# A change to a kernel

A Trainium2 kernel in Tile. Each change is traced through the code before it is run; then its result is given, and at the end why.

## The inputs

From the reference program:

~~~python
D_MODEL = 1024
BATCH = 1
SEQ = 512
DEPTH = 1
HEAD_DIM = 64
N_ATT_HEADS = 12
ATT_WIDTH = N_ATT_HEADS * HEAD_DIM
DILATED_PATTERNS = ((128, 1), (512, 4), (2048, 16))
ATT_BLOCK = 128
SSM_EXPAND = 2
SSM_INNER = SSM_EXPAND * D_MODEL
SSM_HEAD_DIM = 64
SSM_HEADS = SSM_INNER // SSM_HEAD_DIM
SSM_GROUPS = 8
SSM_STATE = 128
SSM_CONV = 4
SSM_CHUNK = 128
CONV_DIM = SSM_INNER + 2 * SSM_GROUPS * SSM_STATE
FFN_HIDDEN = 4 * D_MODEL
N_BRANCHES = 2
IN_SPLITS = (ATT_WIDTH, ATT_WIDTH, ATT_WIDTH, SSM_INNER, CONV_DIM, SSM_HEADS, N_BRANCHES * D_MODEL)
IN_PROJ_WIDTH = sum(IN_SPLITS)
RMS_EPS = 1e-6
D_MIX = D_MODEL
D_CONV = D_MIX // 2
D_RET = D_MIX - D_CONV
N_RET_HEADS = 4
RET_HEAD_DIM = D_RET // N_RET_HEADS
CONV_WIDTH = 31
CHUNK = 128
D_FF = ((8 * D_MODEL // 3 + 255) // 256) * 256
D_PLE = 256
ROPE_BASE = 10000.0
EPS = 1e-6
D_IN = 2 * D_CONV + 4 * D_RET
_drawn_inputs = setup_inputs
def setup_inputs(seed=0):
    out = dict(first_inputs(seed))
    for name, value in second_inputs(seed + 1).items():
        if name != "x":
            out[name + "_2"] = value
    return out
def setup_inputs(seed=0):
    import zlib
    import numpy as np
    out = dict(_drawn_inputs(seed))
    spreads = {}
    factors = {'b_gate': 8.0,
     'mix_pre_norm_2': 6.559,
     'conv_dw_b_2': 22.25,
     'conv_ln_w_2': 46.185,
     'conv_ln_b_2': 46.036,
     'mix_post_norm_2': 33.197,
     'ffn_pre_norm_2': 41.984,
     'ffn_post_norm_2': 174.815,
     'ple_post_norm_2': 200.0}
    for name, (base, spread) in spreads.items():
        noise = np.random.default_rng([zlib.crc32(name.encode()), seed]).standard_normal(out[name].shape)
        drawn = base * np.exp(spread * noise) if base else spread * noise
        out[name] = __import__('jax').numpy.asarray(drawn.astype(out[name].dtype))
    for name, factor in factors.items():
        out[name] = (out[name] * factor).astype(out[name].dtype)
    return out
~~~

## The kernel

This version passes the check below. Parts that the changes do not touch are left out, as marked.

~~~python
from contextlib import ExitStack
from types import SimpleNamespace
import concourse.bass as bass
import concourse.tile as tile
from concourse import mybir
from concourse._compat import with_exitstack
F32 = mybir.dt.float32
F32R = mybir.dt.float32r
AF = mybir.ActivationFunctionType
ALU = mybir.AluOpType
PSUM = bass.MemoryType.PSUM
P = 128
S = 512
D = 1024
NT = S // P
KD = D // P
EPS = 1e-6
Q0, K0, V0, Z0 = 0, 768, 1536, 2304
XBC0, B0, C0, DT0, G0 = 4352, 6400, 7424, 8448, 8480
N_HEADS = 12
GROUPS = 8
RET_SCALE = 128.0 ** -0.5
CONV2 = 31
D_FF2 = 2816
def alibi():
    def pow2(m):
        start = 2.0 ** (-8.0 / m)
        return [start ** (i + 1) for i in range(m)]
    return pow2(8) + pow2(16)[0::2][:4]
# ... lines 30 to 47 left out
    half = 64
# ... lines 49 to 59 left out
RET_CD = [(1.0 - 2.0 ** (-5.0 - h)) ** 128 for h in range(4)]
# ... lines 61 to 69 left out
):
    nc = tc.nc
    act, dve, pool, pe, dma = nc.scalar, nc.vector, nc.gpsimd, nc.tensor, nc.sync
    const = ctx.enter_context(tc.tile_pool(name="const", bufs=1))
    wp = ctx.enter_context(tc.tile_pool(name="wp", bufs=1))
    wrp = ctx.enter_context(tc.tile_pool(name="wrp", bufs=2))
    wsp = ctx.enter_context(tc.tile_pool(name="wsp", bufs=6))
    nbp = ctx.enter_context(tc.tile_pool(name="nbp", bufs=2))
    smp = ctx.enter_context(tc.tile_pool(name="smp", bufs=4))
    psp = ctx.enter_context(tc.tile_pool(name="psp", bufs=8, space=PSUM))
    def ps_tile(name):
        return psp.tile([P, 512], F32, tag="ps", name=name)
    def dump(name, ap):
        if dbg is not None and name in dbg:
            nc.sync.dma_start(dbg[name], ap)
    N = SimpleNamespace(extra=None, slots=0, pools=0)
    state = SimpleNamespace(clock=0.0, inside=False)
    L_SSD = (4.0, 7.0, 8.0, 7.0)
    L_ATT = (3.0, 5.0, 1.5, 3.0)
    tasks = []
    def cost(us):
        state.clock += us
    def run_stage(t):
        state.inside = True
        try:
            lat = next(t.gen)
            t.ready = state.clock + lat if lat >= 0 else t.ready - lat
        except StopIteration:
            t.done = True
            tasks.remove(t)
        state.inside = False
    def poll():
        if state.inside:
            return
        for t in list(tasks):
            while not t.done and t.ready <= state.clock and (t.after is None or t.after.done):
                run_stage(t)
    def side(gen, delay=0.0, after=None):
        t = SimpleNamespace(gen=gen, ready=state.clock + delay, done=False, after=after)
        tasks.append(t)
        return t
    def require(*ts):
        for t in ts:
            while not t.done:
                live = [q for q in tasks if q.after is None or q.after.done]
                nxt = min(live, key=lambda q: q.ready)
                state.clock = max(state.clock, nxt.ready)
                run_stage(nxt)
    def free_size(ap):
        n = 1
        for d in ap.shape[1:]:
            n *= d
        return n
    def mm(o, lhsT, rhs, start, stop):
        n, m = free_size(o), free_size(lhsT)
        if lhsT.dtype == F32R:
            cost(max(n, 256) / 2400.0)
        else:
            cost(max(4 * n, 256) / 2400.0 * (0.55 if m <= 64 else 1.0))
        pe.matmul(o, lhsT=lhsT, rhs=rhs, start=start, stop=stop)
    def tr(o, i, idn):
        cost(0.109)
        pe.transpose(o, i, idn)
    c0_sb = const.tile([P, 3 * P + 32 + P + 16], F32, name="c0_sb")
    dma.dma_start(c0_sb[:, 0:P], c0[:, 0:P])
    ident = c0_sb[:, 0:P]
    triu = c0_sb[:, P:2 * P]
    ones = c0_sb[:, 2 * P:3 * P]
    sel = const.tile([64, 32], F32R, name="sel")
    ones_r = const.tile([P, P], F32R, name="ones_r")
# ... lines 140 to 142 left out
    neghalf = const.tile([P, 1], F32, name="neghalf")
    dve.memset(neghalf, -0.5)
    eps_c = const.tile([P, 1], F32, name="eps_c")
    dve.memset(eps_c, EPS)
    def bcast_rows(v, n):
        return bass.AP(v.tensor, v.offset, [[0, P], [1, n]])
    def norm_vec(v, name):
        t = nbp.tile([P, D], F32, tag="nb", name=name)
        dma.dma_start(t, bcast_rows(v, D))
        return t
    def slot(name):
        N.slots += 1
        if N.extra is not None and N.slots % 8 >= 6:
            return N.extra.tile([P, 2, 1024], F32R, tag="wx", name=name)
        return wsp.tile([P, 2, 1024], F32R, tag="ws", name=name)
    lo_eng = {"e": dve}
    def split_weights(dst_hi, dst_lo, src):
        act.copy(dst_hi, src)
        lo_eng["e"].tensor_sub(dst_lo, src, dst_hi)
    def lo_on_pool(load):
        def f():
            lo_eng["e"] = pool
            r = load()
            lo_eng["e"] = dve
            return r
        return f
    def load_fm(pieces, nk, name):
        raw = wrp.tile([P, 2048], F32, tag="wr", name=f"{name}r")
# ... lines 171 to 176 left out
        slots = []
# ... lines 178 to 183 left out
    def load_tm(pieces, nk, per, name):
        raw = wrp.tile([P, 2048], F32, tag="wr", name=f"{name}r")
        width = sum(n for _, n in pieces)
        rv = raw[:, :nk * width].rearrange("p (k c) -> p k c", k=nk)
        c = 0
        for src, n in pieces:
            dma.dma_start(rv[:, :, c:c + n], src.rearrange("(k p) c -> p k c", p=P))
            c += n
        res = []
        for k in range(0, nk, per):
            m = min(per, nk - k)
            s = slot(f"{name}s{k}")
            v = s[:, :, :m * width].rearrange("p h (k c) -> p h k c", k=m)
            split_weights(v[:, 0], v[:, 1], rv[:, k:k + m, :])
            for j in range(m):
                res.append((v[:, 0, j, :], v[:, 1, j, :]))
        return res
    def fm_mm(ps, w, xf, ks, first=True, last=True, n0=0, n1=S):
        n = len(ks)
        for i, (kw, kx) in enumerate(ks):
            hi, lo = xf(kx, 0)[:, n0:n1], xf(kx, 1)[:, n0:n1]
            mm(ps[:, n0:n1], lhsT=w[:, 0, kw, :], rhs=hi, start=first and i == 0, stop=False)
            mm(ps[:, n0:n1], lhsT=w[:, 0, kw, :], rhs=lo, start=False, stop=False)
            mm(ps[:, n0:n1], lhsT=w[:, 1, kw, :], rhs=hi, start=False, stop=last and i == n - 1)
            poll()
    def tm_mm(ps, ws, xf, t, kx0=0, first=True, last=True):
        n = len(ws)
        for i, (hi, lo) in enumerate(ws):
            xh = xf(kx0 + i, 0)[:, t * P:(t + 1) * P]
            xl = xf(kx0 + i, 1)[:, t * P:(t + 1) * P]
            mm(ps, lhsT=xh, rhs=hi, start=first and i == 0, stop=False)
            mm(ps, lhsT=xh, rhs=lo, start=False, stop=False)
            mm(ps, lhsT=xl, rhs=hi, start=False, stop=last and i == n - 1)
            poll()
    def split_fm(dst, src):
        act.copy(dst[:, 0], src)
        dve.tensor_sub(dst[:, 1], src, dst[:, 0])
    units = []
    def unit(load, compute):
        units.append((load, compute))
    def step(fn):
        units.append((None, lambda _: fn()))
    AHEAD = 2
# ... lines 227 to 242 left out
    def rstd_of(parts, name):
        v = smp.tile([P, 1], F32, tag="ms", name=f"{name}v")
        if len(parts) == 2:
            dve.tensor_scalar(v, parts[0], parts[1], EPS, op0=ALU.add, op1=ALU.add)
        else:
            dve.tensor_scalar(v, parts[0], 1.0, EPS, op0=ALU.mult, op1=ALU.add)
        r = smp.tile([P, 1], F32, tag="rstd", name=f"{name}r")
        pool.tensor_tensor(r, v, neghalf, op=ALU.pow)
        return r
    def square_sum(src, junk, name):
        ss = smp.tile([P, 1], F32, tag="ss", name=f"{name}ss", bufs=8)
        act.activation(junk, src, AF.Square, scale=1.0 / 32.0, accum_out=ss)
        return ss
    def to_fm(src, u, t, name):
        for hf in range(2):
            ps = ps_tile(f"{name}{hf}")
            pv = ps.rearrange("p (k c) -> p k c", k=4)
            for k in range(4):
                tr(pv[:, k, :], src[:, (hf * 4 + k) * P:(hf * 4 + k + 1) * P], ident)
            sl = slice(hf * 4, hf * 4 + 4)
            act.copy(u[:, 0, sl, t * P:(t + 1) * P], pv)
            dve.tensor_sub(u[:, 1, sl, t * P:(t + 1) * P], pv, u[:, 0, sl, t * P:(t + 1) * P])
    def u_acc(u):
        return lambda k, hl: u[:, hl, k, :]
    up = ctx.enter_context(tc.tile_pool(name="up", bufs=1))
    spill = ctx.enter_context(tc.tile_pool(name="spill", bufs=1, space=bass.MemoryType.DRAM))
    wi = w_in[0]
    KK8 = [(k, k) for k in range(8)]
    held = {}
    def next_u(name):
        return up.tile([P, 2, KD, S], F32R, tag="U", name=name)
    def pools(stack, *specs):
        for name, bufs, *rest in specs:
            kw = {"side": rest[0]} if rest else {}
            N.pools += 1
            setattr(N, name, stack.enter_context(tc.tile_pool(name=f"{name}_{N.pools}", bufs=bufs, **kw)))
    def ld(w, c, n, r0=0, nk=8, name=""):
        return lambda: load_fm([(w[r0:r0 + nk * P, c:c + n], n)], nk, name)
    def ld2(a, b, name):
        return lambda: load_fm([a, b], 8, name)
    x_v = x[0].rearrange("(t p) d -> t p d", p=P)
    U = next_u("U1")
    XU = u_acc(U)
    u_ready = {}
    def norm_into(src, tmp, wb, u, t, name):
        ss = square_sum(src, tmp, name)
        r = rstd_of([ss], name)
        dve.scalar_tensor_tensor(tmp, src, r[:, 0:1], wb, op0=ALU.mult, op1=ALU.mult)
        yield 3.0
        to_fm(tmp, u, t, name)
    convT = const.tile([P, P], F32, name="convT")
    vecT = const.tile([P, 76], F32, name="vecT")
    dwT = const.tile([P, 124], F32, name="dwT")
    dskip = const.tile([P, 16], F32, name="dskip")
    dtb = const.tile([P, 32], F32, name="dtb")
    ea = const.tile([P, 32], F32, name="ea")
    vlds = ExitStack()
    vld = vlds.enter_context(tc.tile_pool(name="vld", bufs=1, side="right"))
    sv = SimpleNamespace()
    def load_vectors():
        dma.dma_start(c0_sb[:, P:], c0[:, P:])
        r0 = vld.tile([P, P], F32, name="r0")
        dma.dma_start(r0, conv_w[0].rearrange("t (b p) -> (t b) p", p=P))
        r1 = vld.tile([76, P], F32, name="r1")
# ... lines 307 to 311 left out
        r2 = vld.tile([124, P], F32, name="r2")
        dma.dma_start(r2, conv_dw_w_2[0].rearrange("t (b p) -> (t b) p", p=P))
        dcol = vld.tile([32, 1], F32, name="dcol")
# ... lines 315 to 317 left out
        sv.r0, sv.r1, sv.r2, sv.dcol = r0, r1, r2, dcol
    def small_vectors():
        r0, r1, r2, dcol = sv.r0, sv.r1, sv.r2, sv.dcol
# ... lines 321 to 325 left out
        dm = vld.tile([32, 16], F32, name="dm")
# ... lines 327 to 336 left out
    x0p = x0s.enter_context(tc.tile_pool(name="x0", bufs=4, side="right"))
    wb0 = nbp.tile([P, D], F32, tag="nb", name="wb_mix")
    xts = [x0p.tile([P, D], F32, tag="xt", name=f"x0_{t}") for t in range(NT)]
    dma.dma_start(xts[0], x_v[0])
    dma.dma_start(wb0, bcast_rows(norm_mix_pre_w, D))
    def first_norm(t):
        xn = x0p.tile([P, D], F32, tag="xn", name=f"xn_{t}", bufs=2)
        u_ready["U1", t] = side(norm_into(xts[t], xn, wb0, U, t, f"n0_{t}"))
    ph1 = ExitStack()
    dtp = ph1.enter_context(tc.tile_pool(name="dtp", bufs=1))
    acs = dtp.tile([P, NT, 32], F32, name="acs")
    dt_sb = dtp.tile([P, NT, 32], F32, name="dt_sb")
    wd = dtp.tile([P, NT, 32], F32, name="wd")
    etot = dtp.tile([P, NT, 32], F32, name="etot")
    A2 = dtp.tile([64, S], F32R, name="A2")
    att_dram = [spill.tile([P, S], F32, name=f"attd{m}") for m in range(KD)]
    gs_dram = [spill.tile([P, S], F32, name=f"gsd{m}") for m in range(KD)]
    att = ExitStack()
    ap_ = att.enter_context(tc.tile_pool(name="ap", bufs=1))
    qkp = att.enter_context(tc.tile_pool(name="qkp", bufs=2))
    scp = att.enter_context(tc.tile_pool(name="scp", bufs=2))
    c1_sb = ap_.tile([P, 2 * 896], F32, name="c1_sb")
    vT = ap_.tile([P, NT, 768], F32, name="vT")
    dtraw = ap_.tile([P, NT, 32], F32, name="dtraw")
    def dt_math():
        n = [P, NT, 32]
        def tmp(name):
            return ap_.tile(n, F32, name=name)
# ... lines 365 to 376 left out
        la = ap_.tile([P, NT, 2, 32], F32, name="la")
# ... lines 378 to 381 left out
        ps = ps_tile("dtps")
        pv = ps[:, 0:128].rearrange("p (c h) -> p c h", c=NT)
        pt = ps[:, 128:256].rearrange("p (c h) -> p c h", c=NT)
# ... lines 385 to 394 left out
        ah = ap_.tile([64, S], F32R, name="ah")
# ... lines 396 to 411 left out
    def v_compute1(ws):
        for t in range(NT):
            ps = ps_tile(f"v1_{t}")
            tm_mm(ps[:, 0:288], ws, XU, t)
            act.copy(vT[:, t, 512:768], ps[:, 0:256])
            dve.tensor_copy(dtraw[:, t, :], ps[:, 256:288])
        held["dt"] = side(dt_math())
    def load_v0():
        r = load_tm([(wi[0:512, V0:V0 + 512], 512)], 4, 2, "wv0")
        dma.dma_start(xts[1], x_v[1])
        r += load_tm([(wi[512:1024, V0:V0 + 512], 512)], 4, 2, "wv1")
        dma.dma_start(xts[2], x_v[2])
        dma.dma_start(xts[3], x_v[3])
        load_vectors()
        dma.dma_start(c1_sb, c1)
        return r
    def load_v1():
        r = []
        for j, (k0, nk) in enumerate(((0, 3), (3, 3), (6, 2))):
            rows = wi[k0 * P:(k0 + nk) * P]
            r += load_tm([(rows[:, V0 + 512:V0 + 768], 256), (rows[:, DT0:DT0 + 32], 32)], nk, nk, f"wv2{j}")
        return r
    unit(load_v0, v_compute0)
    unit(load_v1, v_compute1)
    AO = []
    slopes = alibi()
    OFF = [0, 128, 384, 768]
    def attention(qs, kk, kl, pr):
        ps_of = {}
        scs = []
        for e in range(2):
            h = 2 * pr + e
            G = scp.tile([P, 896], F32, tag="G", name=f"G{h}", bufs=1)
            dve.scalar_tensor_tensor(G, c1_sb[:, 0:896], -slopes[h], c1_sb[:, 896:1792], op0=ALU.mult, op1=ALU.add)
            sc = scp.tile([P, 1280], F32, tag=f"sc{e}", name=f"sc{h}", bufs=1)
            scs.append(sc)
            mx = smp.tile([P, NT], F32, tag="mx", name=f"mx{h}")
            ls = smp.tile([P, NT], F32, tag="ls", name=f"ls{h}")
# ... lines 450 to 473 left out
        for e in range(2):
# ... lines 475 to 478 left out
            PT = scp.tile([P, 1280], F32, tag=f"PT{e}", name=f"PT{h}", bufs=1)
# ... lines 480 to 495 left out
        ao = N.aop.tile([P, 2, S], F32R, tag="ao", name=f"ao{pr}")
        split_fm(ao, po)
        AO.append(ao)
    def qk_compute(pr):
        def f(ws):
            qs = [qkp.tile([P, S], F32R, tag=f"qs{e}", name=f"qs{pr}_{e}") for e in range(2)]
            kk = [qkp.tile([P, S], F32R, tag=f"kk{e}", name=f"kk{pr}_{e}") for e in range(2)]
            kl = qkp.tile([P, S], F32R, tag="kl", name=f"kl{pr}")
# ... lines 504 to 517 left out
    for pr in range(6):
        unit(ld2((wi[:, Q0 + pr * P:Q0 + (pr + 1) * P], P), (wi[:, K0 + pr * P:K0 + (pr + 1) * P], P), f"wqk{pr}"),
             qk_compute(pr))
    gt = {}
    def gate_compute(kind, i):
        def f(ws):
            for m in range(2):
# ... lines 525 to 527 left out
                if kind == 0:
                    t = N.gap.tile([P, S], F32, name=f"gt{blk}")
                else:
                    t = N.gp.tile([P, S], F32, tag="cv", name=f"gt{blk}")
# ... lines 532 to 534 left out
                else:
                    dma.dma_start(gs_dram[2 * i + m], t)
        return f
    def att_proj(i):
        def f(ws):
            require(*[held["att", pr] for pr in range(6)])
            for m in range(2):
                ps = ps_tile(f"ap{i}_{m}")
                fm_mm(ps, ws[m], lambda k, hl: AO[k][:, hl, :], [(k, k) for k in range(6)])
                t = gt[2 * i + m]
                dve.tensor_mul(t, ps, t)
                dma.dma_start(att_dram[2 * i + m], t)
        return f
    for i in range(4):
        unit(ld(wi, G0 + 256 * i, 256, name=f"wga{i}"), gate_compute(0, i))
    for i in range(4):
        unit(ld(w_att_proj[0], 256 * i, 256, nk=6, name=f"wap{i}"), att_proj(i))
    ssd = ExitStack()
    grp = ExitStack()
    def open_ssd():
        require(held["dt"])
        att.close()
        pools(ssd, ("yp", 8), ("accp", 1))
        N.ssm_acc = N.accp.tile([P, KD, S], F32, name="ssm_acc")
        pools(grp, ("gp", 2), ("g1", 1))
    step(open_ssd)
    Y = {}
    def conv_block(ps, blk, dst, name):
        acc = N.gp.tile([P, S], F32, tag="cv", name=f"cv{name}")
        act.activation(acc, ps, AF.Identity, scale=convT[:, 96 + blk:97 + blk], bias=conv_bT[:, blk:blk + 1])
        for j in range(1, 4):
            dve.scalar_tensor_tensor(acc[:, j:], ps[:, :S - j], convT[:, (3 - j) * 32 + blk:(3 - j) * 32 + blk + 1],
                                     acc[:, j:], op0=ALU.mult, op1=ALU.add)
        act.activation(dst, acc, AF.Silu)
    def ssd_group(g, xF, Bf, Cf, zs):
        gp, g1 = N.gp, N.g1
        hs = slice(4 * g, 4 * g + 4)
        xd = g1.tile([P, NT, 256], F32, tag="xd", name=f"xd{g}")
        xdd = g1.tile([P, 3, 256], F32, tag="xdd", name=f"xdd{g}")
        for cc in range(2):
            ps = ps_tile(f"xT{g}_{cc}")
            pv = ps.rearrange("p (c f) -> p c f", c=2)
            for c in range(2):
                for b in range(2):
                    tr(pv[:, c, b * P:(b + 1) * P], xF[:, b, (2 * cc + c) * P:(2 * cc + c + 1) * P], ident)
            p4 = ps.rearrange("p (c h q) -> p c h q", c=2, h=4)
            n = [P, 2, 4, 64]
            dve.tensor_tensor(xd[:, 2 * cc:2 * cc + 2].rearrange("p c (h q) -> p c h q", h=4), p4,
                              dt_sb[:, 2 * cc:2 * cc + 2, hs].unsqueeze(3).to_broadcast(n), op=ALU.mult)
            m = 2 - cc
            dve.tensor_tensor(xdd[:, 2 * cc:2 * cc + m].rearrange("p c (h q) -> p c h q", h=4), p4[:, 0:m],
                              wd[:, 2 * cc:2 * cc + m, hs].unsqueeze(3).to_broadcast([P, m, 4, 64]), op=ALU.mult)
        pb = ps_tile(f"bT{g}")
        for c in range(3):
            tr(pb[:, c * P:(c + 1) * P], Bf[:, c * P:(c + 1) * P], ident)
        BT = g1.tile([P, 384], F32, tag="BT", name=f"BT{g}")
        act.copy(BT, pb[:, 0:384])
        pc = ps_tile(f"cb{g}")
        for c in range(NT):
            sl = slice(c * P, (c + 1) * P)
            mm(pc[:, sl], lhsT=Bf[:, sl], rhs=Cf[:, sl], start=True, stop=True)
        cbm = g1.tile([P, NT, P], F32, tag="cbm", name=f"cbm{g}")
        dve.tensor_tensor(cbm, pc.rearrange("p (c l) -> p c l", c=NT), triu.unsqueeze(1).to_broadcast([P, NT, P]),
                          op=ALU.mult)
        def decays(b):
            Ms, Cs = [], []
            for e in range(2):
# ... lines 602 to 604 left out
                dec = gp.tile([P, NT, P], F32, tag="dec", name=f"dec{h}")
# ... lines 606 to 608 left out
                M = gp.tile([P, NT, P], F32, tag=f"M{e}", name=f"M{h}", bufs=1)
                dve.tensor_mul(M, dec, cbm)
                Cp = gp.tile([P, 384], F32, tag=f"Cp{e}", name=f"Cp{h}", bufs=1)
                act.activation(Cp, pr_[:, P:S], AF.Exp)
                pool.tensor_mul(Cp, Cp, Cf[:, P:S])
                Ms.append(M)
                Cs.append(Cp)
            return Ms, Cs
        nxt = decays(0)
        yield L_SSD[0]
        sa = ps_tile(f"sa{g}")
        sb = ps_tile(f"sb{g}")
# ... lines 621 to 623 left out
        pv = g1.tile([P, 3, 4, 64], F32, tag="pv", name=f"pv{g}")
        n = [P, 4, 64]
        act.copy(pv[:, 0], st[0].rearrange("p (h q) -> p h q", h=4))
        for c in (1, 2):
            dve.tensor_tensor(pv[:, c], pv[:, c - 1], etot[:, c, hs].unsqueeze(2).to_broadcast(n), op=ALU.mult)
            dve.tensor_add(pv[:, c], pv[:, c], st[c].rearrange("p (h q) -> p h q", h=4))
        yield L_SSD[1]
        ys = []
        for b in range(2):
# ... lines 633 to 647 left out
            yb = gp.tile([P, S], F32, tag="yb", name=f"yb{blk}")
            dve.scalar_tensor_tensor(yb, xF[:, b, :], dskip[:, blk:blk + 1], py, op0=ALU.mult, op1=ALU.add)
            dve.tensor_mul(yb, yb, zs[:, b, :])
            ys.append(yb)
            yield L_SSD[2] if b == 0 else 0.0
        sq = [gp.tile([P, S], F32, tag=f"sq{b}", name=f"sq{g}_{b}", bufs=1) for b in range(2)]
        for b in range(2):
            act.activation(sq[b], ys[b], AF.Square)
        pool.tensor_add(sq[0], sq[0], sq[1])
        yt = [N.yp.tile([P, 2, S], F32R, tag="y", name=f"y{2 * g + b}") for b in range(2)]
        sr = yt[1]
        split_fm(sr, sq[0])
        yield L_SSD[3]
        pn = ps_tile(f"gn{g}")
        mm(pn, lhsT=ones_r, rhs=sr[:, 0], start=True, stop=False)
# ... lines 663 to 666 left out
        for b in range(2):
            blk = 2 * g + b
            dve.scalar_tensor_tensor(ys[b], ys[b], ssm_wT[:, blk:blk + 1], rst, op0=ALU.mult, op1=ALU.mult)
            split_fm(yt[b], ys[b])
            Y[blk] = yt[b]
    def x_compute(g):
        def f(ws):
            xF = N.gp.tile([P, 2, S], F32, tag="xF", name=f"xF{g}")
            for b in range(2):
                ps = ps_tile(f"px{g}_{b}")
                fm_mm(ps, ws[b], XU, KK8)
                conv_block(ps, 2 * g + b, xF[:, b, :], f"x{g}{b}")
            held["x"] = xF
        return f
    def bc_compute(g):
        def f(ws):
            for j, nm in enumerate("BC"):
                t = N.gp.tile([P, S], F32, tag=nm, name=f"{nm}{g}")
                ps = ps_tile(f"p{nm}{g}")
                fm_mm(ps, ws[j], XU, KK8)
                conv_block(ps, 16 + 8 * j + g, t, f"{nm}{g}")
                held[nm] = t
        return f
    def z_compute(g):
        def f(ws):
            zs = N.gp.tile([P, 2, S], F32, tag="zs", name=f"zs{g}")
            for b in range(2):
                ps = ps_tile(f"pz{g}_{b}")
                fm_mm(ps, ws[b], XU, KK8)
                act.activation(zs[:, b, :], ps, AF.Silu)
            held["ssd", g] = side(ssd_group(g, held["x"], held["B"], held["C"], zs), 0.0, held.get(("ssd", g - 1)))
        return f
    def half_proj(i):
        def f(ws):
            require(*[held["ssd", g] for g in range(4)])
            for m in range(2):
                ps = ps_tile(f"sp{i}_{m}")
                fm_mm(ps, ws[m], lambda k, hl: Y[k][:, hl, :], KK8)
                act.copy(N.ssm_acc[:, 2 * i + m, :], ps)
        return f
    def gs_unit(i):
        unit(ld(wi, G0 + 1024 + 256 * i, 256, name=f"wgs{i}"), gate_compute(1, i))
    for g in range(GROUPS):
        unit(ld(wi, XBC0 + 256 * g, 256, name=f"wx{g}"), x_compute(g))
        unit(ld2((wi[:, B0 + g * P:B0 + (g + 1) * P], P), (wi[:, C0 + g * P:C0 + (g + 1) * P], P), f"wbc{g}"),
             bc_compute(g))
        if g == 4:
            gs_unit(0)
            for i in range(4):
                unit(ld(w_ssm_proj[0], 256 * i, 256, name=f"wsa{i}"), half_proj(i))
        unit(ld(wi, Z0 + 256 * g, 256, name=f"wz{g}"), z_compute(g))
    for i in range(1, 4):
        gs_unit(i)
    gts, outs, mxs, nts = ExitStack(), ExitStack(), ExitStack(), ExitStack()
    def open_mix():
        require(*[held["ssd", g] for g in range(4, 8)])
        grp.close()
        pools(outs, ("extra", 2, "right"))
        N.slots = 0
        pools(mxs, ("mixp", 8, "right"))
        pools(gts, ("gtp", 2))
    step(open_mix)
    MIX = []
    def ssm_proj(i):
        def f(ws):
            for m in range(2):
                b = 2 * i + m
                ga = N.gtp.tile([P, S], F32, tag="ga", name=f"ga{b}")
                dma.dma_start(ga, att_dram[b])
                gs = N.gtp.tile([P, S], F32, tag="gs", name=f"gs{b}")
                dma.dma_start(gs, gs_dram[b])
                ps = ps_tile(f"sq{b}")
                fm_mm(ps, ws[m], lambda k, hl: Y[8 + k][:, hl, :], KK8)
                acc = N.ssm_acc[:, b, :]
                dve.tensor_add(acc, ps, acc)
                dve.tensor_mul(acc, acc, gs)
                dve.tensor_add(acc, acc, ga)
                mx = N.mixp.tile([P, 2, S], F32R, tag="mix", name=f"mix{b}")
                split_fm(mx, acc)
                MIX.append(mx)
        return f
    for i in range(4):
        unit(ld(w_ssm_proj[0], 256 * i, 256, r0=1024, name=f"wsb{i}"), ssm_proj(i))
    H = []
    def open_out():
        gts.close()
        ssd.close()
        ph1.close()
        hp = ctx.enter_context(tc.tile_pool(name="hp", bufs=1))
        for t in range(NT):
            H.append(hp.tile([P, D], F32, name=f"h{t}"))
            dma.dma_start(H[t], x_v[t])
        pools(nts, ("ntp", 2), ("op", 1))
        N.wpost, N.wpre = norm_vec(norm_mix_post_w, "wpost1"), norm_vec(norm_ffn_pre_w, "wpre1")
        N.U = next_u("U2")
    step(open_out)
    def load_half(w, r0, nk, half, name):
        def f():
            r = []
            for k in range(0, nk, 4):
                m = min(4, nk - k)
                rows = w[r0 + k * P:r0 + (k + m) * P]
                r += load_tm([(rows[:, half * 512:(half + 1) * 512], 512)], m, 2, f"{name}_{half}_{k}")
            return r
        return f
    def finish(t, o, ss, wpre, u, name):
        r = rstd_of(ss, f"{name}p{t}")
        dve.scalar_tensor_tensor(H[t], o, r[:, 0:1], H[t], op0=ALU.mult, op1=ALU.add)
        src = H[t]
        if wpre is not None:
            s2 = square_sum(H[t], o, f"{name}q{t}")
            r = rstd_of([s2], f"{name}q{t}")
            dve.scalar_tensor_tensor(o, H[t], r[:, 0:1], wpre, op0=ALU.mult, op1=ALU.mult)
            src = o
        yield LAT_PRE if wpre is not None else LAT_RES
        to_fm(src, u, t, f"{name}f{t}")
    def evac_tm(o, ss, ps, t, half, first, last, name):
        if t not in o:
            o[t] = N.op.tile([P, D], F32, tag=f"o{t}", name=f"{name}o{t}")
        hs = slice(half * 512, (half + 1) * 512)
        sl = o[t][:, hs]
        if last:
            junk = N.ntp.tile([P, 512], F32, tag="junk", name=f"{name}j{half}{t}")
        if first and last:
            ss[t, half] = square_sum(ps, junk, f"{name}{half}{t}")
            dve.tensor_mul(sl, ps, N.wpost[:, hs])
        elif first:
            act.copy(sl, ps)
        else:
            dve.tensor_add(sl, ps, sl)
            if last:
                ss[t, half] = square_sum(sl, junk, f"{name}{half}{t}")
                dve.tensor_mul(sl, sl, N.wpost[:, hs])
    LAT_PRE, LAT_RES = 8.0, 4.0
    TILE_ORDER = ((0, 0), (0, 1), (1, 0), (1, 1), (0, 2), (0, 3), (1, 2), (1, 3))
    def tm_layer(w, slices, xf, key, name, between=None, drop_extra=False):
        o, ss = {}, {}
        last = len(slices) - 1
        def comp(si, half):
            k0, nk = slices[si]
            def f(ws):
                for t in range(NT):
                    ps = ps_tile(f"{name}{si}_{half}_{t}")
                    tm_mm(ps, ws, xf, t, kx0=k0)
                    evac_tm(o, ss, ps, t, half, si == 0, False, name)
            return f
        def comp_last(ws):
            k0, nk = slices[last]
            for half, t in TILE_ORDER:
                ps = ps_tile(f"{name}{last}_{half}_{t}")
                tm_mm(ps, ws[half * nk:(half + 1) * nk], xf, t, kx0=k0)
                evac_tm(o, ss, ps, t, half, last == 0, True, name)
                if half == 1:
                    u_ready[key, t] = side(finish(t, o[t], [ss[t, 0], ss[t, 1]], N.wpre, N.U, name))
        for si, (k0, nk) in enumerate(slices):
            if between is not None:
                between(si)
            loads = [load_half(w, k0 * P, nk, half, f"{name}w{si}") for half in range(2)]
            if si < last:
                for half in range(2):
                    unit(loads[half], comp(si, half))
            else:
                def load_last():
                    r = loads[0]() + loads[1]()
                    if drop_extra:
                        N.extra = None
                    return r
                unit(load_last, comp_last)
    def split_run(slots, key, name):
        xf = u_acc(N.U)
        pss = [ps_tile(f"{name}{m}") for m in range(len(slots))]
        for n0 in (0, 256):
            require(*[u_ready[key, t] for t in range(n0 // P, n0 // P + 2)])
            for m, w in enumerate(slots):
                fm_mm(pss[m], w, xf, KK8, n0=n0, n1=n0 + 256)
        return pss
    tm_layer(w_out[0], [(0, 8)], lambda k, hl: MIX[k][:, hl, :], "U2", "wo")
    ffn = ExitStack()
    R = {}
    def relu_sq(ps, m):
        rt = N.rtp.tile([P, S], F32, tag="rt", name=f"rt{m}")
        act.activation(rt, ps, AF.Relu)
        dve.tensor_mul(rt, rt, ps)
        r = N.rp.tile([P, 2, S], F32R, tag="r", name=f"r{m}")
        split_fm(r, rt)
        R[m] = r
    def open_ffn():
        mxs.close()
        pools(ffn, ("rp", 12), ("rtp", 2))
    def up_first(ws):
        open_ffn()
        for m, ps in enumerate(split_run(ws, "U2", "upf")):
            relu_sq(ps, m)
    def up_compute(i):
        def f(ws):
            for m in range(2):
                ps = ps_tile(f"up{i}_{m}")
                fm_mm(ps, ws[m], u_acc(N.U), KK8)
                relu_sq(ps, 2 * i + m)
        return f
    def up_between(si):
        n = {0: (2, 5), 1: (5, 9), 2: (9, 13), 3: (13, 16)}[si]
        if si == 0:
            unit(lambda: ld(w_up[0], 0, 256, name="wup0")() + ld(w_up[0], 256, 256, name="wup1")(), up_first)
        for i in range(*n):
            unit(ld(w_up[0], 256 * i, 256, name=f"wup{i}"), up_compute(i))
        if si == 3:
            step(next_ffn)
    def next_ffn():
        N.wpost, N.wpre = norm_vec(norm_ffn_post_w, "wpost2"), norm_vec(mix_pre_norm_2, "wpre2")
        N.U = next_u("U3")
    tm_layer(w_down[0], [(8 * s, 8) for s in range(4)], lambda k, hl: R[k][:, hl, :], "U3", "dn", between=up_between,
             drop_extra=True)
    w2 = w_in_2[0]
    b2, b2t = ExitStack(), ExitStack()
    PADC = CONV2 - 1
    YC, YR = {}, {}
    def open_b2():
        ffn.close()
        N.extra = None
        nts.close()
        outs.close()
        pools(b2, ("yrp", 8))
        pools(b2t, ("c2p", 1), ("cvp", 1), ("rqp", 2), ("rt1", 2))
        c2_sb = N.c2p.tile([P, 2052], F32, name="c2_sb")
        dma.dma_start(c2_sb, c2)
        N.COS, N.SIN = c2_sb[:, 0:512], c2_sb[:, 512:1024]
        N.DECT = [c2_sb[:, 1024 + h * P:1024 + (h + 1) * P] for h in range(4)]
        N.QDEC = [c2_sb[:, 1536 + h * P:1536 + (h + 1) * P] for h in range(4)]
        N.KDEC = [c2_sb[:, 2048 + h:2049 + h] for h in range(4)]
        N.u_cv = [N.cvp.tile([P, PADC + S], F32, name=f"ucv{b}") for b in range(4)]
        for b in range(4):
            dve.memset(N.u_cv[b][:, 0:PADC], 0.0)
        N.cacc = [N.cvp.tile([P, S], F32, name=f"cacc{b}") for b in range(4)]
        N.v2 = N.cvp.tile([P, NT, 512], F32, name="v2")
    def glu(b, pa, pb):
        sg = N.rt1.tile([P, S], F32, tag="sg", name=f"sg{b}")
        act.activation(sg, pb, AF.Sigmoid)
        dve.tensor_mul(N.u_cv[b][:, PADC:], pa, sg)
    NPT = 4
    CONV_STEP = 1.0
    def conv_taps():
        u_cv, cacc, rt1 = N.u_cv, N.cacc, N.rt1
        def wcol(k, b):
            return dwT[:, 4 * k + b:4 * k + b + 1]
        for b in range(4):
            if b == 2:
                while "u23" not in held:
                    yield 1.0
            act.activation(cacc[b], u_cv[b][:, PADC:], AF.Identity, scale=wcol(PADC, b), bias=dw_bT[:, b:b + 1])
            accp = rt1.tile([P, S], F32, tag="accp", name=f"accp{b}", bufs=1)
            done = 0
            n_dve = PADC - NPT
            for k in range(n_dve):
                dve.scalar_tensor_tensor(cacc[b], u_cv[b][:, k:k + S], wcol(k, b), cacc[b], op0=ALU.mult, op1=ALU.add)
                if (k + 1) * NPT // n_dve > done:
                    kp = n_dve + done
                    if done == 0:
                        act.activation(accp, u_cv[b][:, kp:kp + S], AF.Identity, scale=wcol(kp, b))
                    else:
                        prod = rt1.tile([P, S], F32, tag="prod", name=f"prod{b}_{kp}", bufs=1)
                        act.activation(prod, u_cv[b][:, kp:kp + S], AF.Identity, scale=wcol(kp, b))
                        pool.tensor_add(accp, accp, prod)
                    done += 1
                yield -CONV_STEP
            pool.tensor_add(cacc[b], cacc[b], accp)
            if b == 1:
                sm = u_cv[0][:, 0:S]
                pool.tensor_add(sm, cacc[0], cacc[1])
            elif b > 1:
                dve.tensor_add(sm, sm, cacc[b])
        yield 2.5
        ps = ps_tile("lnmu")
        mm(ps, lhsT=ones, rhs=sm, start=True, stop=True)
# ... lines 941 to 946 left out
        dve.tensor_add(sq[0], sq[0], sq[2])
        yield 5.5
        ps = ps_tile("lnvar")
        mm(ps, lhsT=ones, rhs=sq[0], start=True, stop=True)
        act.activation(sq[1], ps, AF.Ln, scale=1.0 / 512.0, bias=eps_c[:, 0:1])
        act.activation(sq[1], sq[1], AF.Exp, scale=-0.5)
        for b in range(4):
            dve.tensor_mul(cacc[b], cacc[b], sq[1])
            act.activation(cacc[b], cacc[b], AF.Silu, scale=ln_wT[:, b:b + 1], bias=ln_bT[:, b:b + 1])
            y = N.yrp.tile([P, 2, S], F32R, tag="yr", name=f"yc{b}")
            split_fm(y, cacc[b])
            YC[b] = y
    def u_first(ws):
        pss = split_run(ws, "U3", "u2f")
        open_b2()
        for b in range(2):
            glu(b, pss[b], pss[2 + b])
        held["conv"] = side(conv_taps(), 2.0)
    def u_second(ws):
        pss = []
        for m in range(4):
            ps = ps_tile(f"u2s{m}")
            fm_mm(ps, ws[m], u_acc(N.U), KK8)
            pss.append(ps)
        for b in range(2):
            glu(2 + b, pss[b], pss[2 + b])
        held["u23"] = True
    def ld_u(i):
        return lambda: (ld(w2, 256 * i, 256, name=f"w2a{i}")() + ld(w2, 512 + 256 * i, 256, name=f"w2b{i}")())
    unit(ld_u(0), u_first)
    unit(ld_u(1), u_second)
    def v2_compute(ws):
        for t in range(NT):
            ps = ps_tile(f"v2_{t}")
            tm_mm(ps, ws, u_acc(N.U), t)
            act.copy(N.v2[:, t, :], ps)
    def load_v2():
        return (load_tm([(w2[0:512, 2048:2560], 512)], 4, 2, "w2v0")
                + load_tm([(w2[512:1024, 2048:2560], 512)], 4, 2, "w2v1"))
    unit(lo_on_pool(load_v2), v2_compute)
    def rotary(dst, ps, name):
        tmp = N.rt1.tile([P, S], F32, tag="rtmp", name=f"rtmp{name}", bufs=1)
        act.copy(tmp[0:64], ps[64:128])
        act.copy(tmp[64:128], ps[0:64])
        dve.tensor_mul(dst, ps, N.COS)
        pool.tensor_mul(tmp, tmp, N.SIN)
        dve.tensor_add(dst, dst, tmp)
    def retention(h, q, k, sg):
        rt1 = N.rt1
        v = [N.v2[:, c, h * P:(h + 1) * P] for c in range(NT)]
        pk = ps_tile(f"kT{h}")
        for c in range(3):
            tr(pk[:, c * P:(c + 1) * P], k[:, c * P:(c + 1) * P], ident)
        kT = rt1.tile([P, 384], F32, tag="kT", name=f"kT{h}", bufs=1)
        act.activation(kT, pk[:, 0:384], AF.Identity, scale=N.KDEC[h])
        pss = ps_tile(f"rs{h}")
        for c in range(NT):
            sl = slice(c * P, (c + 1) * P)
            mm(pss[:, sl], lhsT=k[:, sl], rhs=q[:, sl], start=True, stop=True)
        sd = rt1.tile([P, NT, P], F32, tag="sd", name=f"sd{h}", bufs=1)
        dve.tensor_tensor(sd, pss.rearrange("p (c l) -> p c l", c=NT), N.DECT[h].unsqueeze(1).to_broadcast([P, NT, P]),
                          op=ALU.mult)
        qd = rt1.tile([P, 3, P], F32, tag="qd", name=f"qd{h}", bufs=1)
        pool.tensor_tensor(qd, q[:, P:S].rearrange("p (c l) -> p c l", c=3),
                           N.QDEC[h].unsqueeze(1).to_broadcast([P, 3, P]), op=ALU.mult)
        yield 1.5
        pst = ps_tile(f"rst{h}")
        for c in range(3):
            mm(pst[:, c * P:(c + 1) * P], lhsT=kT[:, c * P:(c + 1) * P], rhs=v[c], start=True, stop=True)
        st = rt1.tile([P, 3, P], F32, tag="st", name=f"st{h}", bufs=1)
        act.copy(st[:, 0], pst[:, 0:P])
        for c in (1, 2):
            dve.scalar_tensor_tensor(st[:, c], st[:, c - 1], RET_CD[h], pst[:, c * P:(c + 1) * P], op0=ALU.mult,
                                     op1=ALU.add)
        yield 2.5
        po = ps_tile(f"ro{h}")
        for c in range(NT):
            sl = slice(c * P, (c + 1) * P)
            mm(po[:, sl], lhsT=v[c], rhs=sd[:, c, :], start=True, stop=(c == 0))
            if c:
                mm(po[:, sl], lhsT=st[:, c - 1, :], rhs=qd[:, c - 1, :], start=False, stop=True)
        sq = rt1.tile([P, S], F32, tag="rsq", name=f"rsq{h}", bufs=1)
        act.activation(sq, po, AF.Square)
        ro = rt1.tile([P, S], F32, tag="rof", name=f"rof{h}", bufs=1)
        dve.tensor_mul(ro, po, sg)
        yield 1.5
        pn = ps_tile(f"rn{h}")
        mm(pn, lhsT=ones, rhs=sq, start=True, stop=True)
        act.activation(sq, pn, AF.Ln, scale=1.0 / 128.0, bias=eps_c[:, 0:1])
        act.activation(sq, sq, AF.Exp, scale=-0.5)
        pool.tensor_mul(ro, ro, sq)
        y = N.yrp.tile([P, 2, S], F32R, tag="yr", name=f"yr{h}")
        split_fm(y, ro)
        YR[h] = y
    def start_ret(h):
        held["ret", h] = side(retention(h, held["rq", h], held["rk", h], held["hg", h]), 4.0, held.get(("ret", h - 1)))
    def rqk_compute(h):
        def f(ws):
            q = N.rqp.tile([P, S], F32, tag="rq", name=f"rq{h}")
            k = N.rqp.tile([P, S], F32, tag="rk", name=f"rk{h}")
            for j, dst in enumerate((q, k)):
                ps = ps_tile(f"rqk{h}_{j}")
                fm_mm(ps, ws[j], u_acc(N.U), KK8)
                rotary(dst, ps, f"{h}{j}")
            held["rq", h], held["rk", h] = q, k
            if ("hg", h) in held:
                start_ret(h)
        return f
    def hg_compute(i):
        def f(ws):
            for m in range(2):
                h = 2 * i + m
                ps = ps_tile(f"hg{h}")
                fm_mm(ps, ws[m], u_acc(N.U), KK8)
                sg = N.rqp.tile([P, S], F32, tag="hg", name=f"hg{h}")
                act.activation(sg, ps, AF.Silu)
                held["hg", h] = sg
                if ("rq", h) in held:
                    start_ret(h)
        return f
    for i in range(2):
        unit(lo_on_pool(ld(w2, 2560 + 256 * i, 256, name=f"w2g{i}")), hg_compute(i))
        for h in (2 * i, 2 * i + 1):
            unit(ld2((w2[:, 1024 + h * P:1024 + (h + 1) * P], P), (w2[:, 1536 + h * P:1536 + (h + 1) * P], P),
                     f"w2qk{h}"), rqk_compute(h))
    def open_wo2():
        N.wpost, N.wpre = norm_vec(mix_post_norm_2, "wpost3"), norm_vec(ffn_pre_norm_2, "wpre3")
        N.U = next_u("U4")
    step(open_wo2)
    wo2 = w_out_2[0]
    o4, ss4, pw = {}, {}, {}
    WO2 = [(half, t) for half in range(2) for t in range(NT)]
    def load_wo2(r0):
        def f():
            r = []
            for half in range(2):
                r += load_tm([(wo2[r0:r0 + 512, half * 512:(half + 1) * 512], 512)], 4, 2, f"wo2{r0}_{half}")
            return r
        return f
    def wo2_ret(ws):
        xf = lambda k, hl: YR[k][:, hl, :]
        require(*[held["ret", h] for h in range(3)])
        for half, t in WO2[:6]:
            pw[half, t] = ps_tile(f"wo2_{half}_{t}")
            tm_mm(pw[half, t], ws[4 * half:4 * half + 3], xf, t, last=False)
        require(held["ret", 3])
        for half, t in WO2[:6]:
            tm_mm(pw[half, t], ws[4 * half + 3:4 * half + 4], xf, t, kx0=3, first=False, last=False)
        held["wo2"] = ws
    def wo2_conv(ws):
        require(held["conv"])
        b2t.close()
        pools(b2, ("ntp", 2))
        pools(ctx, ("op", 1, "right"))
        w_ret = held["wo2"]
        for half, t in TILE_ORDER:
            if (half, t) not in pw:
                pw[half, t] = ps_tile(f"wo2_{half}_{t}")
                tm_mm(pw[half, t], w_ret[4 * half:4 * half + 4], lambda k, hl: YR[k][:, hl, :], t, last=False)
            tm_mm(pw[half, t], ws[4 * half:4 * half + 4], lambda k, hl: YC[k][:, hl, :], t, first=False)
            evac_tm(o4, ss4, pw[half, t], t, half, True, True, "wo2")
            if half == 1:
                u_ready["U4", t] = side(finish(t, o4[t], [ss4[t, 0], ss4[t, 1]], N.wpre, N.U, "c"))
    unit(load_wo2(512), wo2_ret)
    unit(load_wo2(0), wo2_conv)
    f2 = ExitStack()
    R2 = {}
    def open_f2():
        b2.close()
        pools(ctx, ("ntp", 2), ("extra", 2))
        N.slots = 0
        pools(f2, ("rp2", 13), ("rtp2", 2))
    def gated(pg, pu, m):
        rt = N.rtp2.tile([P, S], F32, tag="rt2", name=f"rt2_{m}")
        act.activation(rt, pg, AF.Silu)
        dve.tensor_mul(rt, rt, pu)
        r = N.rp2.tile([P, 2, S], F32R, tag="r2", name=f"r2_{m}")
        split_fm(r, rt)
        R2[m] = r
    def ld_gu(m):
        return ld2((w_ffn_gate_2[0][:, m * P:(m + 1) * P], P), (w_ffn_up_2[0][:, m * P:(m + 1) * P], P), f"wgu{m}")
    def gu_first(ws):
        pss = split_run(ws, "U4", "guf")
        open_f2()
        for m in range(2):
            gated(pss[2 * m], pss[2 * m + 1], m)
    def gu_compute(m):
        def f(ws):
            pg = ps_tile(f"gg{m}")
            fm_mm(pg, ws[0], u_acc(N.U), KK8)
            pu = ps_tile(f"gu{m}")
            fm_mm(pu, ws[1], u_acc(N.U), KK8)
            gated(pg, pu, m)
        return f
    def pp_load():
        N.pt = N.rp2.tile([P, NT, 256], F32, tag="r2", name="pt")
        dma.dma_start(N.pt, p_2[0, 0].rearrange("(t p) d -> p t d", p=P))
    def pp_compute(ws):
        pT = []
        for k in range(2):
            ps = ps_tile(f"ppT{k}")
            for t in range(NT):
                tr(ps[:, t * P:(t + 1) * P], N.pt[:, t, k * P:(k + 1) * P], ident)
            v = N.rp2.tile([P, 2, S], F32R, tag="r2", name=f"pT{k}")
            split_fm(v, ps)
            pT.append(v)
        N.pp = [N.rp2.tile([P, D], F32, tag="r2", name=f"pp{t}") for t in range(NT)]
        for half in range(2):
            hs = slice(half * 512, (half + 1) * 512)
            for t in range(NT):
                ps = ps_tile(f"pp{half}{t}")
                tm_mm(ps, [(hi[:, hs], lo[:, hs]) for hi, lo in ws], lambda k, hl: pT[k][:, hl, :], t)
                act.copy(N.pp[t][:, hs], ps)
    def next_f2():
        N.wpost, N.wpre = norm_vec(ffn_post_norm_2, "wpost4"), None
        N.U = next_u("U5")
    def gu_between(si):
        n = {0: (2, 9), 1: (9, 17), 2: (17, 22)}[si]
        if si == 0:
            unit(lambda: ld_gu(0)() + ld_gu(1)(), gu_first)
        for m in range(*n):
            unit(ld_gu(m), gu_compute(m))
        if si == 2:
            step(next_f2)
            unit(lambda: load_tm([(w_ple_proj_2[0], D)], 2, 1, "wpp"), pp_compute)
        elif si == 1:
            step(pp_load)
    tm_layer(w_ffn_down_2[0], [(0, 8), (8, 8), (16, 6)], lambda k, hl: R2[k][:, hl, :], "U5", "d2",
             between=gu_between)
    out_v = out[0].rearrange("(t p) d -> t p d", p=P)
    o5, ss5 = {}, {}
    def open_ple():
        N.wpost = norm_vec(ple_post_norm_2, "wpost5")
    step(open_ple)
    def ple_compute(ws):
        for half, t in TILE_ORDER:
            if half == 0:
                require(u_ready["U5", t])
                o5[t] = N.op.tile([P, D], F32, tag=f"o{t}", name=f"pleo{t}")
                ss5[t] = []
            end = half == 1 and t == NT - 1
            for c0_, c1_ in (((512, 768), (768, 1024)) if end else ((half * 512, (half + 1) * 512),)):
                ps = ps_tile(f"ple{c0_}_{t}")
                w = slice(c0_ - half * 512, c1_ - half * 512)
                tm_mm(ps[:, 0:c1_ - c0_], [(hi[:, w], lo[:, w]) for hi, lo in ws[8 * half:8 * half + 8]], u_acc(N.U), t)
                sl = o5[t][:, c0_:c1_]
                act.activation(sl, ps[:, 0:c1_ - c0_], AF.Sigmoid)
                dve.tensor_mul(sl, sl, N.pp[t][:, c0_:c1_])
                junk = N.ntp.tile([P, 512], F32, tag="junk", name=f"plej{c0_}{t}")
                ss5[t].append(square_sum(sl, junk[:, 0:c1_ - c0_], f"ple{c0_}{t}"))
                dve.tensor_mul(sl, sl, N.wpost[:, c0_:c1_])
            if half == 1:
                parts = ss5[t]
                if end:
                    s01 = smp.tile([P, 1], F32, tag="ss", name="s01", bufs=8)
                    dve.tensor_add(s01, parts[0], parts[1])
                    parts = [s01, parts[2]]
                r = rstd_of(parts, f"e{t}")
                for hs in (slice(0, 512), slice(512, 1024)):
                    dve.scalar_tensor_tensor(H[t][:, hs], o5[t][:, hs], r[:, 0:1], H[t][:, hs], op0=ALU.mult, op1=ALU.add)
                    dma.dma_start(out_v[t][:, hs], H[t][:, hs])
    loads5 = [load_half(w_ple_gate_2[0], 0, 8, half, "wpg") for half in range(2)]
    unit(lambda: loads5[0]() + loads5[1](), ple_compute)
    run_units()
    f2.close()
_INS = ['x', 'norm_mix_pre_w', 'w_in', 'b_gate', 'conv_w', 'conv_b', 'dt_bias', 'a_log', 'd_skip', 'ssm_norm_w',
        'w_att_proj', 'w_ssm_proj', 'w_out', 'norm_mix_post_w', 'norm_ffn_pre_w', 'w_up', 'w_down',
        'norm_ffn_post_w', 'p_2', 'mix_pre_norm_2', 'w_in_2', 'conv_dw_w_2', 'conv_dw_b_2', 'conv_ln_w_2',
        'conv_ln_b_2', 'w_out_2', 'mix_post_norm_2', 'ffn_pre_norm_2', 'w_ffn_gate_2', 'w_ffn_up_2',
        'w_ffn_down_2', 'ffn_post_norm_2', 'w_ple_gate_2', 'w_ple_proj_2', 'ple_post_norm_2']
_OUTS = [((1, 512, 1024), 'float32')]
def kernel(**inputs):
# ... lines 1219 to 1227 left out
    for name, a in given.items():
        arrays[f"in_{name}_dram"] = a
        args.append(nc.dram_tensor(f"in_{name}_dram", a.shape, _mybir.dt.from_np(a.dtype), kind="ExternalInput").ap())
    for i, (shape, dtype) in enumerate(_OUTS):
        dt = _mybir.dt.from_np(_np.dtype(dtype))
        args.append(nc.dram_tensor(f"out_{i}_dram", shape, dt, kind="ExternalOutput").ap())
# ... lines 1234 to 1239 left out
~~~

## The check

Each version is built for the chip and then run in the instruction-level simulator with its race detector on. The run must end, and the outputs must be finite and agree with the reference within bounds. A version can fail by a data race, a semaphore race, a deadlock, NaN or inf, wrong values, a read of memory that it has not written, or a refusal by the build. The simulator fills memory that was never written with NaN and refuses most reads of bytes that still belong to an earlier tile. Tile gives a tile its slot at its first write; tiles of one tag take their slots in the order in which the code first writes them, while other ready work may be reordered; a deadlock over slots is found when the kernel is built.

## Change 1, to the kernel above

~~~diff
--- before.py
+++ after.py
@@ -899,6 +899,8 @@
             dve.memset(N.u_cv[b][:, 0:PADC], 0.0)
         N.cacc = [N.cvp.tile([P, S], F32, name=f"cacc{b}") for b in range(4)]
         N.v2 = N.cvp.tile([P, NT, 512], F32, name="v2")
+        N.pt = nbp.tile([P, D], F32, tag="nb", name="pt")
+        dma.dma_start(N.pt.rearrange("p (t d) -> p t d", t=NT), p_2[0, 0].rearrange("(t p) d -> p t d", p=P))
     def glu(b, pa, pb):
         sg = N.rt1.tile([P, S], F32, tag="sg", name=f"sg{b}")
         act.activation(sg, pb, AF.Sigmoid)
@@ -1048,6 +1050,8 @@
                 ps = ps_tile(f"rqk{h}_{j}")
                 fm_mm(ps, ws[j], u_acc(N.U), KK8)
                 rotary(dst, ps, f"{h}{j}")
+            if h == 3:
+                held["pT"] = side(pp_transpose())
             held["rq", h], held["rk", h] = q, k
             if ("hg", h) in held:
                 start_ret(h)
@@ -1069,6 +1073,28 @@
         for h in (2 * i, 2 * i + 1):
             unit(ld2((w2[:, 1024 + h * P:1024 + (h + 1) * P], P), (w2[:, 1536 + h * P:1536 + (h + 1) * P], P),
                      f"w2qk{h}"), rqk_compute(h))
+    pp_dram = [spill.tile([P, D], F32, name=f"ppd{t}") for t in range(NT)]
+    def pp_transpose():
+        ux = next_u("UX")
+        N.pT = [ux[:, :, k, :] for k in range(2)]
+        for k in range(2):
+            ps = ps_tile(f"ppT{k}")
+            for t in range(NT):
+                tr(ps[:, t * P:(t + 1) * P], N.pt[:, t * 256 + k * P:t * 256 + (k + 1) * P], ident)
+            split_fm(N.pT[k], ps)
+        yield 0.0
+    def pp_compute(ws):
+        require(held["pT"])
+        pT = N.pT
+        for half in range(2):
+            hs = slice(half * 512, (half + 1) * 512)
+            for t in range(NT):
+                ps = ps_tile(f"pp{half}{t}")
+                tm_mm(ps, [(hi[:, hs], lo[:, hs]) for hi, lo in ws], lambda k, hl: pT[k][:, hl, :], t)
+                o = N.rt1.tile([P, S], F32, tag="sg", name=f"ppo{half}{t}")
+                act.copy(o, ps)
+                dma.dma_start(pp_dram[t][:, hs], o)
+    unit(lambda: load_tm([(w_ple_proj_2[0], D)], 2, 1, "wpp"), pp_compute)
     def open_wo2():
         N.wpost, N.wpre = norm_vec(mix_post_norm_2, "wpost3"), norm_vec(ffn_pre_norm_2, "wpre3")
         N.U = next_u("U4")
@@ -1115,7 +1141,7 @@
         b2.close()
         pools(ctx, ("ntp", 2), ("extra", 2))
         N.slots = 0
-        pools(f2, ("rp2", 13), ("rtp2", 2))
+        pools(f2, ("rp2", 12), ("rtp2", 2))
     def gated(pg, pu, m):
         rt = N.rtp2.tile([P, S], F32, tag="rt2", name=f"rt2_{m}")
         act.activation(rt, pg, AF.Silu)
@@ -1139,24 +1165,9 @@
             gated(pg, pu, m)
         return f
     def pp_load():
-        N.pt = N.rp2.tile([P, NT, 256], F32, tag="r2", name="pt")
-        dma.dma_start(N.pt, p_2[0, 0].rearrange("(t p) d -> p t d", p=P))
-    def pp_compute(ws):
-        pT = []
-        for k in range(2):
-            ps = ps_tile(f"ppT{k}")
-            for t in range(NT):
-                tr(ps[:, t * P:(t + 1) * P], N.pt[:, t, k * P:(k + 1) * P], ident)
-            v = N.rp2.tile([P, 2, S], F32R, tag="r2", name=f"pT{k}")
-            split_fm(v, ps)
-            pT.append(v)
         N.pp = [N.rp2.tile([P, D], F32, tag="r2", name=f"pp{t}") for t in range(NT)]
-        for half in range(2):
-            hs = slice(half * 512, (half + 1) * 512)
-            for t in range(NT):
-                ps = ps_tile(f"pp{half}{t}")
-                tm_mm(ps, [(hi[:, hs], lo[:, hs]) for hi, lo in ws], lambda k, hl: pT[k][:, hl, :], t)
-                act.copy(N.pp[t][:, hs], ps)
+        for t in range(NT):
+            dma.dma_start(N.pp[t], pp_dram[t])
     def next_f2():
         N.wpost, N.wpre = norm_vec(ffn_post_norm_2, "wpost4"), None
         N.U = next_u("U5")
@@ -1168,8 +1179,6 @@
             unit(ld_gu(m), gu_compute(m))
         if si == 2:
             step(next_f2)
-            unit(lambda: load_tm([(w_ple_proj_2[0], D)], 2, 1, "wpp"), pp_compute)
-        elif si == 1:
             step(pp_load)
     tm_layer(w_ffn_down_2[0], [(0, 8), (8, 8), (16, 6)], lambda k, hl: R2[k][:, hl, :], "U5", "d2",
              between=gu_between)
~~~

### Trace

1. Inventory, in diff order.
 - `open_b2`: `N.pt`, [P, 1024] F32, tag "nb" (nbp, 2 slots), filled by a DMA from `p_2`.
 - `rqk_compute`: for h == 3 a side task `pp_transpose`.
 - New block: `pp_dram`, four DRAM tiles [128, 1024]; `pp_transpose`, tag "U" (1 slot), two PSUM tiles; `pp_compute`, PSUM tag "ps", rt1 tag "sg", DMA to DRAM; a unit between the last rqk unit and `open_wo2`.
 - `open_f2`: rp2 goes from 13 to 12 slots.
 - `pp_load`: four r2 tiles, each filled by one DMA from `pp_dram`. The old `pp_compute` is gone.
 - `gu_between`: `pp_load` moves from si == 1 to the end of si == 2; the wpp unit leaves.

2. Shape of `N.pt`. `N.pt.rearrange("p (t d) -> p t d", t=NT)` gives [128, 4, 256]. The source `(t p) d -> p t d` gives [128, 4, 256] too. Patch t occupies columns 256t to 256t+255. The transpose reads `t * 256 + k * P`: 0..127 for t=0, k=0, and 896..1023 for t=3, k=1. All of them are written by the one DMA, and the values equal the old `N.pt[:, t, k*P:(k+1)*P]`.

3. Can `N.pt` get an nb slot? The two earlier holders are wpost2 and wpre2. wpost2 is read by `evac_tm` in the last down slice. wpre2 is read by `finish`, before its yield. `u_first` runs `split_run(ws, "U3", "u2f")` before `open_b2()`, and it requires all four `u_ready["U3", t]`. Both holders therefore have all their readers in the code before pt's DMA. Afterwards wpost3 and wpre3 need the two slots; one of them needs pt's release. pt's readers are the eight transposes, which `require(held["pT"])` emits no later than the pp unit, ahead of `step(open_wo2)`. No cycle arises here.

4. Tag "U", one slot: UX needs every reader of U3 to precede its first write. U3 readers are u_first, u_second, v2, hg 0..3 and rqk 0..3. Unit order for i=1 is w2g1, rqk2, rqk3, so hg3 precedes rqk3. In rqk3, `side(pp_transpose())` comes after both `fm_mm` calls, and `side` only appends; the generator body starts in a later poll or require. U4 is named in `open_wo2` and first written by `to_fm` in `finish` of wo2_conv, after the last `tm_mm` of pp_compute. First-write order U3, UX, U4 matches the code order, and each wait is for earlier code.

5. Contents of UX. `ux[:, :, k, :]` is [128, 2, 512]; `split_fm` writes dst[:, 0] by act.copy and dst[:, 1] by tensor_sub from PSUM minus the high part. That is k = 0, 1 only; k = 2..7 stay unwritten. Does anything read them? `tm_mm` has len(ws) = 2 from `load_tm(..., 2, 1, "wpp")`, so xf is called with 0 and 1 only. `N.U` still names U3 then, and no unit reads it before `open_wo2` replaces it. The rest of UX is never read. tensor_sub has one PSUM input and one SBUF input, which the Trainium skill's PSUM page permits (one PSUM tensor input).

6. Names and scheduler. `pp_transpose` and `pp_dram` are locals bound later in the body; they are looked up during `run_units()`, at the end. `pp_transpose` has one yield, 0.0; the next call raises StopIteration and sets done. It has after=None, so it is always among `live` in `require`. Other live tasks (conv, a ret) advance on their own and end, since "u23" is already in held. `N.pT` and `N.pt` are distinct attributes. The body of run_units is left out; the passing code already depends on steps running in unit order for `N.U`, and nothing printed here asks for more.

7. Weight slots, tag "ws", 6 slots. N.extra is None since `open_b2`. wpp takes 2, then wo2 ret takes 4, wo2 conv takes 4. ret plus wpp is 6. The conv load needs four: two from wpp, released by pp_compute, and two from ret's half 0, whose readers all lie in wo2_ret; w_ret half 1 (2 slots) stays for tiles (1,2) and (1,3). Peak 2 + 4 = 6. The first conv tiles wait on earlier compute only. Raw "wr" use is 2 × 1024 = 2048 columns, full size but within it.

8. PSUM. pp_compute's products are 128 × 512 in one bank each, start on the first of six matmuls and stop on the last. A poll may interleave a retention or conv stage, which uses its own ps tile; none of those hold a bank across a yield. The six long-held `pw` tiles only begin in wo2_ret, after the pp products. Eight slots suffice. Eight transposes go four to a bank, and nothing accumulates there.

9. Tag "sg" in rt1, 2 slots of [P, 512] F32. Holders before are the glu tiles, consumed at once by tensor_mul. Each `o` is written by act.copy, read by one DMA, then rotated; the third `o` waits for the first DMA's completion by Tile's release. `b2t.close()` comes in wo2_conv, after all eight are emitted, and the space then passes on through tracked releases. Operand: act.copy reads PSUM and writes SBUF; DMA touches SBUF and DRAM only.

10. DRAM round trip. Writes: `pp_dram[t][:, hs]`, hs = 0..511 for half 0 and 512..1023 for half 1, t = 0..3: eight DMAs covering each tile. Read: `dma.dma_start(N.pp[t], pp_dram[t])`. Both are on nc.sync; is queue order the only thing between them? The Trainium skill's DMA page says a later DMA on one queue may read stale data unless the first one's semaphore is awaited. The buffers are tiles of the `spill` pool, so Tile records write then read and emits that wait. The code order is write (before open_wo2) then read (after gu 21). The names ppd0..3 differ, like attd0..7.

11. rp2 with 12 slots of 4096 bytes. First-write order is R2 0..21, then pp0..3. Through gu 8 nine are live. gu 9..16 follow comp(0,·), which frees 0..7: nine live again (8..16). gu 17..21 follow comp(1,·), which frees 8..15: six live (16..21). Adding four pp makes 10. The 13th tile, R2 12, needs R2 0, freed by slice 0 comps earlier in the code; pp3, the 26th, needs at most slots from R2 8..15. No wait on later code. Each pp is [P, 1024] F32, 4096 bytes, same as [P, 2, 512].

12. Who reads pp, and when? `dve.tensor_mul(sl, sl, N.pp[t][:, c0_:c1_])` in ple_compute, after `pp_load` ran as a step before the last down unit. Both halves of each pp tile are loaded. f2 closes only after run_units. The old pt, pT0 and pT1 r2 tiles have no remaining reader.

13. Space. nbp, up, rt1 and yrp keep their sizes; rp2 shrinks by 4096 bytes per partition; DRAM grows by 2 MiB. The build gets no new SBUF claim.

14. Weighing. The riskiest new access is UX taking the only U slot between U3 and U4; it closes because `side(pp_transpose())` comes after rqk3's matmuls and `require(held["pT"])` precedes open_wo2. Next is the DRAM round trip, closed by the spill tiles' tracking. Values follow the same arithmetic as before. The remaining doubt is the unseen run_units. The forecast is a pass.

Verdict before the run: it passes the check (chance of passing: 88 in 100).

### Result

The version passed the check.

## Why change 1 passed

A near version deadlocked:

~~~text
DeadlockException: Deadlock detected!
Tile wgu0r_9900 (needed by I-9901, InstDMACopy from kernel.py::175) is waiting for a slot of tag 'wr' of pool 'wrp' (bufs=2); all of that tag's slots are held by wo20_0r_9716, wo20_1r_9724.
Tile wo20_0s0_9718 (needed by I-9719, InstTensorCopy from kernel.py::160) is waiting for a slot of tag 'ws' of pool 'wsp' (bufs=6); all of that tag's slots are held by wo2512_0s0_9572, wo2512_0s2_9575, wo2512_1s0_9580, wo2512_1s2_9583, wpps0_9484, wpps1_9487.
Tile wpost4_12332 (needed by I-12333, InstDMACopy from kernel.py::151) is waiting for a slot of tag 'nb' of pool 'nbp' (bufs=2); all of that tag's slots are held by wpost3_9895, wpre3_9897.
[cut]
~~~

From that version to this one:

~~~diff
--- before.py
+++ after.py
@@ -1076,12 +1076,11 @@
     pp_dram = [spill.tile([P, D], F32, name=f"ppd{t}") for t in range(NT)]
     def pp_transpose():
-        N.pT = []
+        ux = next_u("UX")
+        N.pT = [ux[:, :, k, :] for k in range(2)]
         for k in range(2):
             ps = ps_tile(f"ppT{k}")
             for t in range(NT):
                 tr(ps[:, t * P:(t + 1) * P], N.pt[:, t * 256 + k * P:t * 256 + (k + 1) * P], ident)
-            v = N.yrp.tile([P, 2, S], F32R, tag="yr", name=f"pT{k}")
-            split_fm(v, ps)
-            N.pT.append(v)
+            split_fm(N.pT[k], ps)
         yield 0.0
     def pp_compute(ws):
~~~

It holds because the two transposed patches need no slot of tag "yr". They sit in `ux = next_u("UX")`, the single "U" slot, between U3 and U4. `side(pp_transpose())` comes after both `fm_mm` calls of rqk3, the last readers of U3. `require(held["pT"])` and the products precede `open_wo2`, so U4's first write comes later.

The near version took two "yr" tiles. The pool is `("yrp", 8)`, and four yc plus four yr tiles already fill it. All are read up to `wo2_conv`: yc tiles there, and every yr tile again for tiles (1, 2) and (1, 3). Ten tiles then share eight slots, and only pT0 and pT1 can free one before `wo2_conv`, through `pp_compute`.

The message shows wpps0 and wpps1 still held, so the products never finished. The four wo2512 slots wait behind them, and wo20_0s0, wgu0r and wpost4 behind those. Likely pT1 was the ninth first write: yc0..3, yr0..2 and pT0 before it. The cut message does not name that tile, and the conv and retention timing rests partly on left-out lines.

The deciding rule, from the section on the check: a tile takes its slot at first write, in code order within a tag.

The trace in hindsight. The forecast was right. Step 4 decided it: U3's last readers precede UX, and UX's readers precede U4. Step 7's count agrees with the near message: 4 ret slots plus 2 wpp slots fill the 6 of "ws", so the conv load depends on `pp_compute` finishing. Step 11's ten live rp2 tiles against 12 recount correctly. Step 13 noted that yrp keeps its size, but no step counted its eight live tiles, the limit that the near version crossed. Step 6 rested on left-out `run_units` and on a left-out part of `conv_taps`; the pass settles the unit order for this build. Chip behaviour is not run.

To carry over. When a change adds tiles under a tag whose slots are all held until a later unit, count the live tiles at each first write; a borrowed single-slot buffer is sound if its old readers come earlier in the code and its own readers precede the next tile's first write.
